# A change to a kernel

A Trainium2 kernel in raw Bass. Each change is traced through the code before it is run; then its result is given, and at the end why.

## The inputs

From the reference program:

~~~python
D_MODEL = 1024
BATCH = 1
SEQ = 1024
DEPTH = 1
CHUNK = 64
GDN_HEADS = 4
GDN_DK = 128
GDN_DV = 128
GDN_CONV = 4
SWA_Q_HEADS = 8
SWA_KV_HEADS = 2
SWA_HEAD_DIM = 64
WINDOW = 128
WIN_CHUNKS = WINDOW // CHUNK
D_MIX = GDN_HEADS * GDN_DV + SWA_Q_HEADS * SWA_HEAD_DIM
GDN_QKV = 2 * GDN_HEADS * GDN_DK + GDN_HEADS * GDN_DV
GDN_Z = GDN_HEADS * GDN_DV
SWA_Q = SWA_Q_HEADS * SWA_HEAD_DIM
SWA_KV = SWA_KV_HEADS * SWA_HEAD_DIM
D_PROJ = GDN_QKV + GDN_Z + 2 * GDN_HEADS + SWA_Q + 2 * SWA_KV
N_GROUPS = 4
EXPERTS_PER_GROUP = 4
N_EXPERTS = N_GROUPS * EXPERTS_PER_GROUP
TOP_K = 2
D_EXPERT = 256
EPS = 1e-6
kernel_name = "hybrid_gdn_swa_sink_hier_moe"
_drawn_inputs = setup_inputs
def setup_inputs(seed: int = 0) -> dict:
    key = jax.random.key(seed)
    ks = jax.random.split(key, 20)
    f32 = jnp.float32
    nrm = lambda k, shape, s: jax.random.normal(k, shape, f32) * s
    dt = jnp.exp(jax.random.uniform(ks[4], (DEPTH, GDN_HEADS), f32, np.log(1e-3), np.log(1e-1)))
    return {
        "x": jax.random.normal(ks[0], (BATCH, SEQ, D_MODEL), f32),
        "attn_norm_g": 1.0 + nrm(ks[1], (DEPTH, D_MODEL), 0.02),
        "w_in": nrm(ks[2], (DEPTH, D_MODEL, D_PROJ), D_MODEL ** -0.5),
        "conv_w": nrm(ks[3], (DEPTH, GDN_CONV, GDN_QKV), GDN_CONV ** -0.5),
        "gdn_a_log": jnp.log(jax.random.uniform(ks[5], (DEPTH, GDN_HEADS), f32, 1.0, 16.0)),
        "gdn_dt_bias": dt + jnp.log(-jnp.expm1(-dt)),
        "gdn_out_norm_g": 1.0 + nrm(ks[6], (DEPTH, GDN_DV), 0.02),
        "swa_q_norm_g": 1.0 + nrm(ks[7], (DEPTH, SWA_HEAD_DIM), 0.02),
        "swa_k_norm_g": 1.0 + nrm(ks[8], (DEPTH, SWA_HEAD_DIM), 0.02),
        "swa_sinks": nrm(ks[9], (DEPTH, SWA_Q_HEADS), 0.5),
        "w_out": nrm(ks[10], (DEPTH, D_MIX, D_MODEL), D_MIX ** -0.5),
        "ffn_norm_g": 1.0 + nrm(ks[11], (DEPTH, D_MODEL), 0.02),
        "w_group": nrm(ks[12], (DEPTH, D_MODEL, N_GROUPS), D_MODEL ** -0.5),
        "b_group": nrm(ks[13], (DEPTH, N_GROUPS), 0.01),
        "w_expert": nrm(ks[14], (DEPTH, D_MODEL, N_EXPERTS), D_MODEL ** -0.5),
        "b_expert": nrm(ks[15], (DEPTH, N_EXPERTS), 0.01),
        "w_gate_up": nrm(ks[16], (DEPTH, N_EXPERTS, D_MODEL, 2 * D_EXPERT), D_MODEL ** -0.5),
        "w_down": nrm(ks[17], (DEPTH, N_EXPERTS, D_EXPERT, D_MODEL), D_EXPERT ** -0.5),
    }
def setup_inputs(seed=0):
    import zlib
    import numpy as np
    out = dict(_drawn_inputs(seed))
    spreads = {}
    factors = {'attn_norm_g': 2.721,
     'gdn_out_norm_g': 13.13,
     'swa_q_norm_g': 8.0,
     'swa_k_norm_g': 8.0,
     'swa_sinks': 8.0,
     'b_group': 64.0,
     'b_expert': 64.0,
     'ffn_norm_g': 8.0}
    for name, (base, spread) in spreads.items():
        noise = np.random.default_rng([zlib.crc32(name.encode()), seed]).standard_normal(out[name].shape)
        drawn = base * np.exp(spread * noise) if base else spread * noise
        out[name] = __import__('jax').numpy.asarray(drawn.astype(out[name].dtype))
    for name, factor in factors.items():
        out[name] = (out[name] * factor).astype(out[name].dtype)
    return out
~~~

## The kernel

This version passes the check below. Parts that the changes do not touch are left out, as marked.

~~~python
from collections import namedtuple
from contextlib import ExitStack
import numpy as np
import concourse.bass as bass
from concourse import mybir
F32 = mybir.dt.float32
I32 = mybir.dt.int32
ALU = mybir.AluOpType
ACT = mybir.ActivationFunctionType
AX_X = mybir.AxisListType.X
P = 128
EPS = 1e-6
OUT_BUFS = 4
D = 1024
T = 1024
NT = T // P
KD = D // P
H = 4
HP = H * P
DPROJ = 2824
QH, KVH, DH = 8, 2, 64
GRP = QH // KVH
CH = 64
QK = (QH + KVH) * DH
# ... lines 25 to 27 left out
TAIL = SV0 + KVH * DH
CHUNKS = [(0, 512), (512, 512), (1024, 512), (1536, 512), (2048, 512), (2560, 264)]
NC_ = len(CHUNKS)
BANK, TURN_BANK = [0, 1, 0, 0, 1, 0], [1, 0, 1]
KW = 4
HALO = KW - 1
GROUPS, EPG, NE, DE = 4, 4, 16, 256
NL = GROUPS + NE
TOPK = 2
SLOT_TILES = (TOPK * T - NE) // P + NE
LEVELS = [2, 4, 8, 16, 32, 64]
RSQRT_MAGIC = 0x5F3759DF
NSMALL = 15
VF, VS, VB, VL = 17, 12, 38, 12
BIG = 1e30
def build(nc, x, attn_norm_g, w_in, conv_w, a_log, dt_bias, out_norm_g, q_norm_g, k_norm_g, sinks,
          w_out, ffn_norm_g, w_group, b_group, w_expert, b_expert, w_gate_up, w_down, out, dbg=None):
    with ExitStack() as ctx:
        def sb(name, shape, dt=F32):
            return ctx.enter_context(nc.sbuf_tensor(name, [P] + shape, dt))
        def sems(names, about=""):
            return namedtuple("Signals", names)(*[ctx.enter_context(nc.semaphore(about + n)) for n in names.split()])
        x_mid = nc.dram_tensor("x_mid", [T, D], F32).ap()
        h_mid = nc.dram_tensor("h_mid", [T, D], F32).ap()
        y_slots = nc.dram_tensor("y_slots", [SLOT_TILES * P, D], F32).ap()
        w_sb = sb("w_sb", [KD, DPROJ])
        wo_sb = sb("wo_sb", [KD, D])
        ident = sb("ident", [P])
        ones = sb("ones", [P])
        upper = sb("upper", [P])
        upper_strict = sb("upper_strict", [P])
        level_mask = sb("level_mask", [1 + len(LEVELS), P])
        gain1 = sb("gain1", [KD])
        gain2 = sb("gain2", [KD])
        cw = sb("cw", [KW, 3 * H])
        rows = sb("rows", [2 * DH + P + 3 * H + QH + NL])
        GQ, GO, DT, AL, SI, BL = np.cumsum([0, 2 * DH, P, H, H, QH]).tolist()
        gqk = rows[:, GQ:GQ + 2 * DH]
        g_out = rows[:, GO:GO + P]
        dtb = rows[:, DT:DT + H]
        neg_a = rows[:, AL:AL + H]
        sink = rows[:, SI:SI + QH]
        b_rt = rows[:, BL:BL + NL]
        w_rt = sb("w_rt", [KD, NL])
        key_mask = sb("key_mask", [P])
        xt = sb("xt", [D])
        hT = sb("hT", [KD, P])
        pqkv = sb("pqkv", [3 * HP])
        tail = sb("tail", [TAIL])
        ci = sb("ci", [3 * H, HALO + P])
        cv = pqkv[:, :].rearrange("p (h n) -> p h n", n=P)
        qkvT = sb("qkvT", [3 * H, P])
        qkn = sb("qkn", [QH + KVH, DH])
        gsz = sb("gsz", [H, P])
        fs = sb("fs", [80])
        kn = sb("kn", [H, P])
        vt = sb("vt", [H, P])
        knT = sb("knT", [H, P])
        ctmp = sb("ctmp", [3 * H, P])
        dT, aT = ctmp[:, 0:H, :], ctmp[:, H:2 * H, :]
        XT = sb("XT", [H, P])
        qkT = sb("qkT", [H, P])
        aTm = sb("aTm", [2, H, P])
        qkg = aTm[:, :, :, :].rearrange("p a h n -> p (a h n)")[:, 0:QK].rearrange("p (h n) -> p h n", n=DH)
        X = sb("X", [H, P])
        Y = sb("Y", [H, P])
        V = sb("V", [H, P])
        S = sb("S", [H, P])
        bs = sb("bs", [112])
        qT = V
        kWin = sb("kWin", [3, CH])
        vWin = sb("vWin", [2, KVH, DH + 1])
        lg = sb("lg", [NT, NL])
        free = w_sb[:, :, :].rearrange("p k n -> p (k n)")
        taken = [0]
        def part(*shape):
            n = int(np.prod(shape))
            a = free[:, taken[0]:taken[0] + n]
            taken[0] += n
            assert taken[0] <= KD * DPROJ
            if len(shape) == 2:
                return a.rearrange("p (a b) -> p a b", a=shape[0])
            if len(shape) == 3:
                return a.rearrange("p (a b c) -> p a b c", a=shape[0], b=shape[1])
            return a
        wgu = [part(KD, 2 * DE) for _ in range(2)]
        wdn = [part(DE // P, D) for _ in range(2)]
        hg = [part(D) for _ in range(2)]
        hgT = [part(KD, P) for _ in range(2)]
        yo = [part(D) for _ in range(2)]
        tnh, glu, gluT = part(DE), part(DE), part(DE // P, P)
        gmax, m1, m2, sump, gate1, gate2, seen = [part(NT) for _ in range(7)]
        og, es, e1, e2 = [part(NT, GROUPS) for _ in range(4)]
        ex = part(NT * GROUPS + NT)
        prod, pick1, pick2, both_picks = [part(NT, GROUPS, EPG) for _ in range(4)]
        run, slot = part(NT + 1, NE), part(NT, NE)
        over = part(NE, NT)
        tiles_of, tiles_to, base = part(NE), part(NE), part(NE)
        slots = part(TOPK * NT)
        slots_i, mod_i, div_i = [part(TOPK * NT).bitcast(I32) for _ in range(3)]
        mod_f, div_f = part(TOPK * NT), part(TOPK * NT)
        iota_i = part(P).bitcast(I32)
        iota_f, tok_f = part(P), part(NT)
        step_f = part(NT)
        past = part(SLOT_TILES + 1, NE)
        texp_f, texp = part(SLOT_TILES + 1), part(SLOT_TILES + 1).bitcast(I32)
        used = part(1).bitcast(I32)
        idx = part(SLOT_TILES + 1).bitcast(I32)
        hot_mod = [hgT[u // 8].rearrange("p k n -> p (k n)")[:, (u % 8) * P:(u % 8 + 1) * P] for u in range(TOPK * NT)]
        hot_div = yo[0][:, 0:TOPK * NT * 32].rearrange("p (u m) -> p u m", m=32)
        out_a, out_b = [[wgu[b][:, 2 * i:2 * i + 2, :].rearrange("p k n -> p (k n)") for i in range(OUT_BUFS)]
                        for b in range(2)]
        x_all = wo_sb
        y_mix = sb("y_mix", [D])
        sc = sb("sc", [QH, P])
        pT = sb("pT", [QH, P])
        xr = sc[:, :, :].rearrange("p h n -> p (h n)")
        yT, hT2, r, o, o2, kd = pT, pT, vt, X, Y, kn
        pm = [ctx.enter_context(nc.psum_tensor(f"pm{i}", [P, 512], F32)) for i in range(8)]
        def heads(bank, n=P):
            return bank[:, 0:4 * n].rearrange("p (h n) -> p h n", h=4)
        def wide(ap4, n=P):
            return ap4.unsqueeze(2).broadcast_to([P, ap4.shape[1], n])
        L = sems("gain1_loaded consts_loaded ident_made masks_made weights_ready state_zeroed dve_consts x_loaded xr_loaded mid_stored masked")
        w_loaded = [ctx.enter_context(nc.semaphore(f"w_loaded{c}")) for c in range(NC_)]
        wo_loaded = ctx.enter_context(nc.semaphore("wo_loaded"))
        F = sems("ssx_ready h_scaled h_turned hT_ready chunk_done chunk_copied turned ci_copied halo_ready conv_step"
                 " conv_done tanh_ready qkvT_ready sq_ready swa_squared swa_gained qkn_ready u_ready"
                 " exp_ready ln_ready la_ready tz_ready hz_ready gsz_ready front_step scale_step")
        B = sems("kv_turned small_done gi_done kn_ready vt_ready kn_turned knT_ready diff_ready dT_exp dT_ready"
                 " eg_ready kk_done qk_done aT_ready qkT_ready aTm_ready xT0_ready x0_turned x0_copied y_done"
                 " y_copied z_done zt_done x_updated xT_updated ks_done r_ready v0_done v_ready o2_done kd_ready s_done s_updated"
                 " o_ready o_squared ya_ready swa_turned qT_ready kWin_ready kOld_ready vOld_ready vWin_ready scores_done"
                 " top_found sc_ready p_ready p_turned pT_ready pv_done sink_in sink_exp yb_ready y_turned yT_ready out_done"
                 " xm_ready ss2_ready hm_ready hm_turned hT2_ready logits_done lg_ready back_step late_step")
        R = sems("iotas route_step exp_in exp_out picks counts hots idx_summed idx_ready ready", "route_")
        M = sems("turned hT_ready gu_done tanh_ready glu_step glu_ready glu_turned gluT_ready down_done"
                 " y0_ready y1_ready half_summed summed", "slots_")
        gathered, w1_loaded, w2_loaded, y_stored = [
            [ctx.enter_context(nc.semaphore(f"{n}{b}")) for b in range(2)]
            for n in "gathered w1_loaded w2_loaded y_stored".split()]
        a_loaded, b_loaded = [[ctx.enter_context(nc.semaphore(f"{n}{b}")) for b in range(OUT_BUFS)]
                              for n in ("a_loaded", "b_loaded")]
        x_all_loaded = ctx.enter_context(nc.semaphore("x_all_loaded"))
        out_stored = ctx.enter_context(nc.semaphore("out_stored"))
        def run_slots(eng, step, last):
            step(0, 0, 0)
            with eng.Fori(0, SLOT_TILES // 2 - 1) as u:
                step(2 * u + 1, 1, u)
                step(2 * u + 2, 0, u + 1)
            step(SLOT_TILES - 2, 1, SLOT_TILES // 2 - 1)
            step(SLOT_TILES - 1, 0, SLOT_TILES // 2)
            last()
        block = ctx.enter_context(nc.Block())
        def later(t):
            return not isinstance(t, int) or t > 0
        def run_tiles(start, front, body, late, eng):
            start(0)
            front(0)
            body(0, 1, None, 2)
            with eng.Fori(1, NT - 2) as i:
                body(i, i + 1, i - 1, i + 2)
            body(NT - 2, NT - 1, NT - 3, None)
            body(NT - 1, None, NT - 2, None)
            late(NT - 1)
        @block.sync
        def _(sp):
            def col(ap1, n):
                return ap1.rearrange("(k p) -> p k", p=P)
            small = [
                (gain2[:, :], ffn_norm_g[0].rearrange("(k p) -> p k", p=P)),
            ]
            small += [(cw[:, j, :], conv_w[0, j].rearrange("(k p) -> p k", p=P)) for j in range(KW)]
            small += [
                (gqk[:, 0:DH], q_norm_g.broadcast_to([P, DH])),
                (gqk[:, DH:2 * DH], k_norm_g.broadcast_to([P, DH])),
                (g_out, out_norm_g.broadcast_to([P, P])),
                (dtb, dt_bias.broadcast_to([P, H])),
                (neg_a, a_log.broadcast_to([P, H])),
                (sink, sinks.broadcast_to([P, QH])),
                (b_rt[:, 0:GROUPS], b_group.broadcast_to([P, GROUPS])),
                (b_rt[:, GROUPS:NL], b_expert.broadcast_to([P, NE])),
                (w_rt[:, :, 0:GROUPS], w_group[0].rearrange("(k p) n -> p k n", p=P)),
                (w_rt[:, :, GROUPS:NL], w_expert[0].rearrange("(k p) n -> p k n", p=P)),
            ]
            sp.dma_start(xt[:, :], x[0, 0:P, :]).then_inc(L.x_loaded, 16)
            def load_w(c):
                c0, n = CHUNKS[c]
                sp.dma_start(w_sb[:, :, c0:c0 + n],
                             w_in[0, :, c0:c0 + n].rearrange("(k p) n -> p k n", p=P)).then_inc(w_loaded[c], 16)
            sp.dma_start(gain1[:, :], attn_norm_g[0].rearrange("(k p) -> p k", p=P),
                         allow_slow_non_contiguous=True).then_inc(L.gain1_loaded, 16)
            load_w(0)
            for dst, src in small:
                sp.dma_start(dst, src, allow_slow_non_contiguous=True).then_inc(L.consts_loaded, 16)
            def load_rest(t):
                load_w(1)
                load_w(2)
                load_x(1)
                for c in range(3, NC_):
                    load_w(c)
                sp.dma_start(wo_sb[:, :, :], w_out[0].rearrange("(k p) n -> p k n", p=P)).then_inc(wo_loaded, 16)
            def load_x(t):
                if later(t):
                    sp.wait_ge(F.h_turned, t)
                    sp.dma_start(xt[:, :], x[0, bass.ts(t, P), :]).then_inc(L.x_loaded, 16)
            def store(t):
                sp.wait_ge(B.xm_ready, 2 * t + 2)
                sp.dma_start(x_mid[bass.ts(t, P), :], xr).then_inc(L.mid_stored, 16)
                sp.wait_ge(B.hm_ready, t + 1)
                sp.dma_start(h_mid[bass.ts(t, P), :], y_mix[:, :]).then_inc(L.mid_stored, 16)
            def body(t, nx, pv, nn):
                if nn is not None:
                    load_x(nn)
                if pv is not None:
                    store(pv)
                sp.wait_ge(B.p_turned, t + 1)
                sp.dma_start(xr, x[0, bass.ts(t, P), :]).then_inc(L.xr_loaded, 16)
            run_tiles(lambda t: None, load_rest, body, store, sp)
            sp.wait_ge(L.mid_stored, 32 * NT)
            sp.dma_start(x_all[:, :, :], x_mid.rearrange("(t p) d -> p t d", p=P)).then_inc(x_all_loaded, 16)
            def load_w1(m, b):
                e = sp.value_load(texp[0:1, bass.ds(m, 1)], min_val=0, max_val=NE - 1)
                if not isinstance(m, int) or m > 1:
                    sp.wait_ge(M.gu_done, m - 1)
                sp.dma_start(wgu[b], w_gate_up[0, bass.ds(e, 1)].rearrange("o (k p) n -> p (o k) n", p=P)).then_inc(w1_loaded[b], 16)
            def load_w2(m, b):
                e = sp.value_load(texp[0:1, bass.ds(m, 1)], min_val=0, max_val=NE - 1)
                if not isinstance(m, int) or m > 1:
                    sp.wait_ge(M.down_done, 2 * m - 2)
                sp.dma_start(wdn[b], w_down[0, bass.ds(e, 1)].rearrange("o (k p) n -> p (o k) n", p=P)).then_inc(w2_loaded[b], 16)
            def store_y(m, b):
                sp.wait_ge(M.y0_ready, m + 1)
                sp.wait_ge(M.y1_ready, m + 1)
                sp.dma_start(y_slots[bass.ts(m, P), :], yo[b]).then_inc(y_stored[b], 16)
            sp.wait_ge(R.ready, 1)
            load_w1(0, 0)
            load_w2(0, 0)
            load_w1(1, 1)
            load_w2(1, 1)
            load_w1(2, 0)
            with sp.Fori(0, SLOT_TILES // 2 - 1) as u:
                load_w1(2 * u + 3, 1)
                load_w2(2 * u + 2, 0)
                store_y(2 * u, 0)
                load_w1(2 * u + 4, 0)
                load_w2(2 * u + 3, 1)
                store_y(2 * u + 1, 1)
            load_w2(SLOT_TILES - 1, 0)
            for m in range(SLOT_TILES - 3, SLOT_TILES):
                store_y(m, m % 2)
            for b in range(2):
                sp.wait_ge(y_stored[b], 16 * ((SLOT_TILES + 1 - b) // 2))
            for t in range(NT):
                sp.wait_ge(M.summed, t + 1)
                sp.dma_start(out[0, t * P:(t + 1) * P, :], x_all[:, t, :]).then_inc(out_stored, 16)
            sp.wait_ge(out_stored, 16 * NT)
        @block.tensor
        def _(pe):
            def mm(o_, l_, r_, start=True, stop=True):
                return pe.matmul(o_, lhsT=l_, rhs=r_, start=start, stop=stop, skip_group_check=True)
            def turn(o_, in_):
                return pe.transpose(o_, in_, ident[:, :])
            def turn_h(t):
                pe.wait_ge(F.h_scaled, t + 1)
                if not isinstance(t, int) or t:
                    pe.wait_ge(F.chunk_copied, 6 * t)
                for k in range(KD):
                    ins = turn(pm[k // 4][:, (k % 4) * P:(k % 4 + 1) * P], xt[:, k * P:(k + 1) * P])
                ins.then_inc(F.h_turned, 1)
            def project(t, c):
                c0, n = CHUNKS[c]
                if c < 2:
                    pe.wait_ge(F.hT_ready, 2 * t + 2)
                elif c == 2:
                    pe.wait_ge(F.chunk_copied, 6 * t + 1)
                elif c < 5:
                    pe.wait_ge(F.ci_copied, 3 * t + c - 1)
                else:
                    pe.wait_ge(F.chunk_copied, 6 * t + 4)
                if isinstance(t, int) and t == 0:
                    pe.wait_ge(w_loaded[c], 16)
                for k in range(KD):
                    ins = mm(pm[BANK[c]][:, 0:n], hT[:, k, :], w_sb[:, k, c0:c0 + n], k == 0, k == KD - 1)
                ins.then_inc(F.chunk_done, 1)
            def turn_qkv(t, j):
                if j < 2:
                    pe.wait_ge(F.chunk_copied, 6 * t + j + 2)
                else:
                    pe.wait_ge(F.chunk_copied, 6 * t + 3)
                    pe.wait_ge(F.ci_copied, 3 * t + 1)
                for h in range(H):
                    ins = turn(pm[TURN_BANK[j]][:, h * P:(h + 1) * P], pqkv[:, (H * j + h) * P:(H * j + h + 1) * P])
                ins.then_inc(F.turned, 1)
            def start(t):
                turn_h(t)
                project(t, 0)
            def front(t):
                for c in range(1, 3):
                    project(t, c)
                for j in range(3):
                    turn_qkv(t, j)
                for c in range(3, NC_):
                    project(t, c)
                start(1)
            def turn_y(t):
                pe.wait_ge(B.ya_ready, t + 1)
                pe.wait_ge(B.yb_ready, t + 1)
                for k in range(KD):
                    ins = turn(pm[6 + k // 4][:, (k % 4) * P:(k % 4 + 1) * P], y_mix[:, k * P:(k + 1) * P])
                ins.then_inc(B.y_turned, 1)
            def out_half(t, n):
                pe.wait_ge(B.yT_ready, t + 1)
                if isinstance(t, int) and t == 0:
                    pe.wait_ge(wo_loaded, 16)
                for k in range(KD):
                    ins = mm(pm[6 + n][:, :], yT[:, k, :], wo_sb[:, k, n * 512:(n + 1) * 512], k == 0, k == KD - 1)
                ins.then_inc(B.out_done, 1)
            def turn_hm(t):
                pe.wait_ge(B.hm_ready, t + 1)
                for k in range(KD):
                    ins = turn(pm[6 + k // 4][:, (k % 4) * P:(k % 4 + 1) * P], y_mix[:, k * P:(k + 1) * P])
                ins.then_inc(B.hm_turned, 1)
            def logits(t):
                pe.wait_ge(B.hT2_ready, 2 * t + 2)
                for k in range(KD):
                    ins = mm(pm[6][:, 0:NL], hT2[:, k, :], w_rt[:, k, :], k == 0, k == KD - 1)
                ins.then_inc(B.logits_done, 1)
            def late(t):
                turn_y(t)
                out_half(t, 0)
                out_half(t, 1)
                turn_hm(t)
                logits(t)
            def body(t, nx, pv, nn):
                if not later(t):
                    pe.wait_ge(L.masks_made, 1)
                    pe.wait_ge(L.consts_loaded, 16 * NSMALL)
                def ahead(c):
                    if nx is not None:
                        project(nx, c)
                if pv is not None:
                    turn_y(pv)
                ahead(1)
                pe.wait_ge(F.qkvT_ready, t + 1)
                if later(t):
                    pe.wait_ge(B.xT_updated, 6 * t)
                    pe.wait_ge(B.v_ready, t)
                    pe.wait_ge(B.o_ready, t)
                    pe.wait_ge(B.s_updated, t)
                for h in range(H):
                    turn(pm[2][:, h * P:(h + 1) * P], qkvT[:, H + h, :])
                for h in range(H):
                    ins = turn(pm[3][:, h * P:(h + 1) * P], qkvT[:, 2 * H + h, :])
                ins.then_inc(B.kv_turned, 1)
                pe.wait_ge(F.la_ready, t + 1)
                la = fs[:, 20:20 + H]
                for h in range(H):
                    ins = mm(pm[5][:, h * P:(h + 1) * P], la[:, h:h + 1].broadcast_to([P, P]), upper[:, :])
                ins.then_inc(B.gi_done, 1)
                mm(pm[4][:, 8:8 + H], upper[:, :], la)
                mm(pm[4][:, 12:12 + H], ones[:, :], la)
                pe.wait_ge(F.sq_ready, t + 1)
                for h in range(2 * H):
                    ins = mm(pm[4][:, h:h + 1], ctmp[:, h, :], ones[:, 0:1])
                ins.then_inc(B.small_done, 1)
                if pv is not None:
                    out_half(pv, 0)
                pe.wait_ge(B.kn_ready, t + 1)
                for h in range(H):
                    ins = turn(pm[2][:, h * P:(h + 1) * P], kn[:, h, :])
                ins.then_inc(B.kn_turned, 1)
                if pv is not None:
                    out_half(pv, 1)
                pe.wait_ge(B.knT_ready, t + 1)
                pe.wait_ge(B.vt_ready, t + 1)
                for h in range(H):
                    ins = mm(pm[3][:, h * P:(h + 1) * P], knT[:, h, :], knT[:, h, :])
                ins.then_inc(B.kk_done, 1)
                pe.wait_ge(B.diff_ready, t + 1)
                for h in range(H):
                    ins = mm(pm[5][:, h * P:(h + 1) * P], knT[:, h, :], qkvT[:, h, :])
                ins.then_inc(B.qk_done, 1)
                ahead(2)
                pe.wait_ge(B.xT0_ready, t + 1)
                for h in range(H):
                    ins = turn(pm[2][:, h * P:(h + 1) * P], XT[:, h, :])
                ins.then_inc(B.x0_turned, 1)
                if pv is not None:
                    turn_hm(pv)
                pe.wait_ge(B.x0_copied, t + 1)
                n = len(LEVELS)
                for l in range(n):
                    pe.wait_ge(B.aTm_ready, 6 * t + l + 1)
                    if l:
                        pe.wait_ge(B.x_updated, 5 * t + l)
                    else:
                        pe.wait_ge(B.aT_ready, t + 1)
                    for h in range(H):
                        ins = mm(pm[3][:, h * P:(h + 1) * P], aTm[:, l % 2, h, :], X[:, h, :])
                    ins.then_inc(B.y_done, 1)
                    if l == 0:
                        if later(t):
                            pe.wait_ge(B.s_updated, t)
                        for h in range(H):
                            ins = mm(pm[4][:, h * P:(h + 1) * P], knT[:, h, :], S[:, h, :])
                        ins.then_inc(B.ks_done, 1)
                        if pv is not None:
                            logits(pv)
                    elif l == 1 and nx is not None:
                        for j in range(3):
                            turn_qkv(nx, j)
                    elif l == 2:
                        pe.wait_ge(F.qkn_ready, t + 1)
                        if later(t):
                            pe.wait_ge(B.lg_ready, t)
                        for g in range(GRP):
                            turn(pm[6][:, g * P:(g + 1) * P],
                                 qkn[:, KVH * g:KVH * g + KVH, :].rearrange("p h d -> p (h d)"))
                        turn(pm[7][:, 0:P], qkn[:, QH:QH + KVH, :].rearrange("p h d -> p (h d)")).then_inc(B.swa_turned, 1)
                    elif l == 3:
                        ahead(3)
                    elif l == 4:
                        ahead(4)
                    elif l == 5:
                        pe.wait_ge(B.p_ready, t + 1)
                        for h in range(QH):
                            ins = turn(pm[6 + h // 4][:, (h % 4) * P:(h % 4 + 1) * P], sc[:, h, :])
                        ins.then_inc(B.p_turned, 1)
                        ahead(5)
                    pe.wait_ge(B.y_copied, 6 * t + l + 1)
                    if l:
                        pe.wait_ge(B.xT_updated, 6 * t + l)
                    if l < n - 1:
                        for h in range(H):
                            ins = mm(pm[2][:, h * P:(h + 1) * P], XT[:, h, :], Y[:, h, :])
                    else:
# ... lines 465 to 520 left out
            pe.wait_ge(R.ready, 1)
            n_used = pe.value_load(used[0:1, 0:1], min_val=0, max_val=SLOT_TILES)
            def if_used(m, products, nothing):
                if isinstance(m, int) and m < NE:
                    products()
                    return
                with pe.If(n_used > m):
                    products()
                with pe.Else():
                    nothing()
            def turn_rows(m, b, u):
                pe.wait_ge(gathered[b], 16 * u + 16)
                if later(m):
                    pe.wait_ge(M.hT_ready, 2 * m)
                for k in range(KD):
                    ins = turn(pm[k // 4][:, (k % 4) * P:(k % 4 + 1) * P], hg[b][:, k * P:(k + 1) * P])
                ins.then_inc(M.turned, 1)
            def gate_up(m, b, u):
                pe.wait_ge(M.hT_ready, 2 * m + 2)
                pe.wait_ge(w1_loaded[b], 16 * u + 16)
                def products():
                    for k in range(KD):
                        ins = mm(pm[2 + b][:, :], hgT[b][:, k, :], wgu[b][:, k, :], k == 0, k == KD - 1)
                    ins.then_inc(M.gu_done, 1)
                def nothing():
                    mm(pm[2 + b][:, 0:4], ident[:, :], ident[:, 0:4]).then_inc(M.gu_done, 1)
                if_used(m, products, nothing)
            def down(m, b, u):
                pe.wait_ge(M.glu_ready, m + 1)
                for k in range(DE // P):
                    ins = turn(pm[4][:, k * P:(k + 1) * P], glu[:, k * P:(k + 1) * P])
                ins.then_inc(M.glu_turned, 1)
                pe.wait_ge(w2_loaded[b], 16 * u + 16)
                if later(m):
                    pe.wait_ge(M.y0_ready, m)
                    pe.wait_ge(M.y1_ready, m)
                pe.wait_ge(M.gluT_ready, m + 1)
                def products():
                    for n in range(2):
                        for k in range(DE // P):
                            ins = mm(pm[6 + n][:, :], gluT[:, k, :], wdn[b][:, k, n * 512:(n + 1) * 512], k == 0,
                                     k == DE // P - 1)
                        ins.then_inc(M.down_done, 1)
                def nothing():
                    for n in range(2):
                        mm(pm[6 + n][:, 0:4], ident[:, :], ident[:, 0:4]).then_inc(M.down_done, 1)
                if_used(m, products, nothing)
            def step(m, b, u):
                if not isinstance(m, int) or m < SLOT_TILES - 1:
                    turn_rows(m + 1, 1 - b, u + b)
                gate_up(m, b, u)
                if later(m):
                    down(m - 1, 1 - b, u - 1 + b)
            turn_rows(0, 0, 0)
            run_slots(pe, step, lambda: down(SLOT_TILES - 1, 0, SLOT_TILES // 2))
        @block.scalar
        def _(act):
            def square_x(t):
                act.wait_ge(L.x_loaded, 16 * t + 16)
                act.activation(pT[:, :, :], xt[:, :].rearrange("p (k n) -> p k n", n=P), ACT.Square,
                               accum_out=fs[:, 0:1]).then_inc(F.ssx_ready, 1)
            def copy_chunk(t, c):
                c0, n = CHUNKS[c]
                act.wait_ge(F.chunk_done, 6 * t + c + 1)
                dst = pqkv[:, c0:c0 + n] if c < 3 else tail[:, c0 - 3 * HP:c0 - 3 * HP + n]
                if c == 3 and later(t):
                    act.wait_ge(F.gsz_ready, t)
                    act.wait_ge(F.qkn_ready, t)
                    act.wait_ge(F.la_ready, t)
                    act.wait_ge(B.vWin_ready, t)
                act.activation(dst, pm[BANK[c]][:, 0:n], ACT.Copy).then_inc(F.chunk_copied, 1)
            def copy_ci(t, j):
                act.wait_ge(F.turned, 3 * t + j + 1)
                if j == 0:
                    act.wait_ge(F.halo_ready, t + 1)
                act.activation(ci[:, H * j:H * j + H, HALO:HALO + P], heads(pm[TURN_BANK[j]]), ACT.Copy).then_inc(F.ci_copied, 1)
            def gates(t):
                act.wait_ge(F.u_ready, t + 1)
                act.activation(fs[:, 12:12 + H], fs[:, 8:8 + H], ACT.Exp).then_inc(F.exp_ready, 1)
                act.wait_ge(F.exp_ready, t + 1)
                act.activation(fs[:, 16:16 + H], fs[:, 12:12 + H], ACT.Ln, bias=1.0).then_inc(F.ln_ready, 1)
                act.activation(fs[:, 24:24 + H], tail[:, BE0:BE0 + H], ACT.Tanh, scale=0.5)
                if later(t):
                    act.wait_ge(B.ya_ready, t)
                act.activation(gsz[:, :, :], tail[:, Z0:Z0 + HP].rearrange("p (h n) -> p h n", h=H), ACT.Tanh,
                               scale=0.5).then_inc(F.tz_ready, 1)
            def swa_squares(t):
                act.wait_ge(F.chunk_copied, 6 * t + 6)
                if later(t):
                    act.wait_ge(B.xT_updated, 6 * t)
                act.activation(qkg, tail[:, SQ0:SQ0 + QK].rearrange("p (h n) -> p h n", n=DH),
                               ACT.Square).then_inc(F.swa_squared, 1)
            def silu(t):
                act.wait_ge(F.conv_done, t + 1)
                act.activation(ctmp[:, :, :], cv[:, :, :], ACT.Tanh).then_inc(F.tanh_ready, 1)
            def squares(t):
                act.wait_ge(F.qkvT_ready, t + 1)
                act.activation(ctmp[:, 0:2 * H, :], qkvT[:, 0:2 * H, :], ACT.Square).then_inc(F.sq_ready, 1)
# ... lines 619 to 633 left out
            def copy_yT(t):
                act.wait_ge(B.y_turned, t + 1)
                act.activation(yT[:, 0:4, :], heads(pm[6]), ACT.Copy)
                act.activation(yT[:, 4:8, :], heads(pm[7]), ACT.Copy).then_inc(B.yT_ready, 1)
            def square_xm(t):
                act.wait_ge(B.xm_ready, 2 * t + 2)
                act.activation(y_mix[:, :], xr, ACT.Square, accum_out=bs[:, 88:89]).then_inc(B.ss2_ready, 1)
            def late(t):
                copy_yT(t)
                square_xm(t)
            def body(t, nx, pv, nn):
                def ahead(c):
                    if nx is not None:
                        copy_chunk(nx, c)
# ... lines 648 to 663 left out
                for l in range(len(LEVELS)):
                    act.wait_ge(B.y_done, 6 * t + l + 1)
                    act.activation(Y[:, :, :], heads(pm[3]), ACT.Copy).then_inc(B.y_copied, 1)
                    if l == 1 and nx is not None:
                        for j in range(3):
                            copy_ci(nx, j)
# ... lines 670 to 698 left out
            def step(m, b, u):
                act.wait_ge(M.gu_done, m + 1)
                if later(m):
                    act.wait_ge(M.glu_ready, m)
                act.activation(tnh, pm[2 + b][:, 0:DE], ACT.Tanh, scale=0.5).then_inc(M.tanh_ready, 1)
                if later(m):
                    copy_out(m - 1, 1 - b, u - 1 + b)
            def copy_out(m, b, u):
                act.wait_ge(M.down_done, 2 * m + 2)
                if not isinstance(u, int) or u > 0:
                    act.wait_ge(y_stored[b], 16 * u)
                act.activation(yo[b][:, 512:], pm[7][:, :], ACT.Copy).then_inc(M.y1_ready, 1)
            run_slots(act, step, lambda: copy_out(SLOT_TILES - 1, 0, SLOT_TILES // 2))
        @block.vector
        def _(v):
            def stepper(sem, t, per):
                count = [0]
                def step(ins):
                    count[0] += 1
                    ins.then_inc(sem, 1)
                    v.wait_ge(sem, per * t + count[0])
                return step, count
            def rsqrt(step, y, a, tmp, src, scale):
                step(v.tensor_scalar(a, src, scale, EPS, ALU.mult, ALU.add))
                step(v.tensor_scalar(y.bitcast(I32), a.bitcast(I32), 1, None, ALU.logical_shift_right))
                step(v.tensor_scalar(y.bitcast(I32), y.bitcast(I32), -1, RSQRT_MAGIC, ALU.mult, ALU.add))
                for _i in range(3):
                    step(v.tensor_tensor(tmp, y, y, ALU.mult))
                    step(v.scalar_tensor_tensor(tmp, tmp, -0.5, a, ALU.mult, ALU.mult))
                    step(v.scalar_tensor_tensor(y, tmp, 1.5, y, ALU.add, ALU.mult))
            class Front:
                def __init__(self, t):
                    self.t = t
                    self.step, self.count = stepper(F.front_step, t, VF)
                    self.scale_step, self.scale_count = stepper(F.scale_step, t, VS)
                def scale_x(self):
                    v.wait_ge(F.ssx_ready, self.t + 1)
                    rsqrt(self.scale_step, fs[:, 1:2], fs[:, 2:3], fs[:, 3:4], fs[:, 0:1], 1.0 / D)
                    v.tensor_scalar(xt[:, :], xt[:, :], fs[:, 1:2], None, ALU.mult).then_inc(F.h_scaled, 1)
                    assert self.scale_count[0] == VS, self.scale_count
                def copy_hT(self):
                    v.wait_ge(F.h_turned, self.t + 1)
                    if not later(self.t):
                        v.wait_ge(L.gain1_loaded, 16)
                    for b in range(2):
                        v.tensor_tensor(hT[:, 4 * b:4 * b + 4, :], heads(pm[b]), wide(gain1[:, 4 * b:4 * b + 4]),
                                        ALU.mult).then_inc(F.hT_ready, 1)
                def gate_inputs(self):
                    v.wait_ge(F.chunk_copied, 6 * self.t + 5)
                    self.step(v.tensor_tensor(fs[:, 4:8], tail[:, AL0:AL0 + H], dtb, ALU.add))
                    self.step(v.tensor_scalar(fs[:, 12:16], fs[:, 4:8], 0.0, None, ALU.max))
                    v.scalar_tensor_tensor(fs[:, 8:12], fs[:, 12:16], -2.0, fs[:, 4:8], ALU.mult,
                                           ALU.add).then_inc(F.u_ready, 1)
                def gate_outputs(self):
                    v.wait_ge(F.ln_ready, self.t + 1)
                    self.step(v.tensor_scalar(fs[:, 4:8], fs[:, 4:8], 0.0, None, ALU.max))
                    self.step(v.tensor_tensor(fs[:, 16:20], fs[:, 16:20], fs[:, 4:8], ALU.add))
                    v.wait_ge(F.tz_ready, self.t + 1)
                    v.tensor_tensor(fs[:, 20:24], fs[:, 16:20], neg_a, ALU.mult)
                    v.tensor_scalar(fs[:, 28:32], fs[:, 24:28], 0.5, 0.5, ALU.mult, ALU.add).then_inc(F.la_ready, 1)
                    v.wait_ge(F.hz_ready, self.t + 1)
                    v.scalar_tensor_tensor(gsz[:, :, :], gsz[:, :, :], 1.0,
                                           tail[:, Z0:Z0 + HP].rearrange("p (h n) -> p h n", h=H),
                                           ALU.add, ALU.mult).then_inc(F.gsz_ready, 1)
                def attention_norm(self):
                    v.wait_ge(F.swa_squared, self.t + 1)
                    self.step(v.tensor_reduce(fs[:, 32:42], qkg[:, :, :], AX_X, ALU.add))
                    rsqrt(self.step, fs[:, 42:52], fs[:, 52:62], fs[:, 62:72], fs[:, 32:42], 1.0 / DH)
                    v.wait_ge(F.swa_gained, self.t + 1)
                    v.tensor_tensor(qkn[:, 0:QH, :].rearrange("p (g kv) n -> p kv g n", kv=KVH),
                                    tail[:, SQ0:SK0].rearrange("p (kv g n) -> p kv g n", kv=KVH, g=GRP),
                                    fs[:, 42:42 + QH].rearrange("p (kv g) -> p kv g", kv=KVH).unsqueeze(3)
                                    .broadcast_to([P, KVH, GRP, DH]), ALU.mult)
                    v.tensor_tensor(qkn[:, QH:, :], tail[:, SK0:SV0].rearrange("p (h n) -> p h n", n=DH),
                                    wide(fs[:, 42 + QH:52], DH), ALU.mult).then_inc(F.qkn_ready, 1)
                def silu(self):
                    v.wait_ge(F.tanh_ready, self.t + 1)
                    v.scalar_tensor_tensor(qkvT[:, :, :], ctmp[:, :, :], 1.0, cv[:, :, :], ALU.add,
                                           ALU.mult).then_inc(F.qkvT_ready, 1)
            def start(t):
                f = Front(t)
                f.scale_x()
                f.copy_hT()
# ... lines 782 to 799 left out
            class Late:
                def __init__(self, t):
                    self.t = t
                    self.step, self.count = stepper(B.late_step, t, VL)
                def add_x(self, n):
                    if n == 0:
                        v.wait_ge(L.xr_loaded, 16 * self.t + 16)
                    v.wait_ge(B.out_done, 2 * self.t + n + 1)
                    v.tensor_tensor(xr[:, 512 * n:512 * n + 512], xr[:, 512 * n:512 * n + 512], pm[6 + n][:, :],
                                    ALU.add).then_inc(B.xm_ready, 1)
                def norm(self):
                    v.wait_ge(B.ss2_ready, self.t + 1)
                    rsqrt(self.step, bs[:, 89:90], bs[:, 90:91], bs[:, 91:92], bs[:, 88:89], 1.0 / D)
                    v.tensor_scalar(y_mix[:, :], xr, bs[:, 89:90], None, ALU.mult).then_inc(B.hm_ready, 1)
                    assert self.count[0] == VL, self.count
                def copy_hT2(self):
                    v.wait_ge(B.hm_turned, self.t + 1)
                    for b in range(2):
                        v.tensor_tensor(hT2[:, 4 * b:4 * b + 4, :], heads(pm[6 + b]), wide(gain2[:, 4 * b:4 * b + 4]),
                                        ALU.mult).then_inc(B.hT2_ready, 1)
                def copy_logits(self):
                    v.wait_ge(B.logits_done, self.t + 1)
                    v.tensor_tensor(lg[:, bass.ds(self.t, 1), :], pm[6][:, 0:NL].unsqueeze(1), b_rt.unsqueeze(1),
                                    ALU.add).then_inc(B.lg_ready, 1)
            def late(t):
                f = Late(t)
                f.add_x(0)
                f.add_x(1)
                f.norm()
                f.copy_hT2()
                f.copy_logits()
            def body(t, nx_, pv_, nn_):
# ... lines 832 to 837 left out
                def mask_a(l):
                    if l > 1:
                        v.wait_ge(B.y_done, 6 * t + l - 1)
                    v.tensor_tensor(aTm[:, l % 2, :, :], aT[:, :, :],
                                    level_mask[:, l + 1:l + 2, :].broadcast_to([P, H, P]), ALU.mult).then_inc(B.aTm_ready, 1)
# ... lines 843 to 873 left out
                for l in range(len(LEVELS)):
                    if l == 3 and nn:
                        nn.scale_x()
                    v.wait_ge(B.z_done, 6 * t + l + 1)
# ... lines 878 to 893 left out
                    if l == 2:
# ... lines 895 to 898 left out
                        for kv in range(KVH):
                            src = heads(pm[6 + kv])
                            if not later(t):
                                v.tensor_tensor(sc[:, 4 * kv:4 * kv + 4, :], src,
                                                key_mask[:, None, :].broadcast_to([P, GRP, P]),
                                                ALU.add).then_inc(L.masked, 1)
                                v.wait_ge(L.masked, kv + 1)
                                src = sc[:, 4 * kv:4 * kv + 4, :]
                            ins = v.tensor_reduce(top[:, 4 * kv:4 * kv + 4], src, AX_X, ALU.max)
                        ins.then_inc(B.top_found, 1)
                        v.wait_ge(B.top_found, t + 1)
                        step(v.tensor_tensor(top, top, sink, ALU.max))
                        for kv in range(KVH):
                            src = sc[:, 4 * kv:4 * kv + 4, :] if not later(t) else heads(pm[6 + kv])
                            v.tensor_tensor(sc[:, 4 * kv:4 * kv + 4, :], src, wide(top[:, 4 * kv:4 * kv + 4]),
                                            ALU.subtract)
                        v.tensor_tensor(bs[:, 48:56], sink, top, ALU.subtract).then_inc(B.sc_ready, 1)
# ... lines 916 to 956 left out
            step, count = stepper(R.route_step, 0, 0)
            def tt(dst, a, b, op):
                step(v.tensor_tensor(dst, a, b, op))
            def over_last(ap2, n):
                return ap2.unsqueeze(len(ap2.shape)).broadcast_to(list(ap2.shape) + [n])
            def first_only(hot):
                step(v.tensor_copy(seen, hot[:, :, 0]))
                for i in range(1, hot.shape[2]):
                    tt(hot[:, :, i], hot[:, :, i], seen, ALU.is_gt)
                    tt(seen, seen, hot[:, :, i], ALU.max)
# ... lines 967 to 990 left out
            step(v.memset(run[:, 0, :], 0.0))
            tot = pm[0][:, P:2 * P].rearrange("p (t e) -> p t e", e=NE)
            for t in range(NT):
                tt(run[:, t + 1, :], tot[:, t, :], run[:, t, :], ALU.add)
            tt(slot, pm[0][:, 0:P].rearrange("p (t e) -> p t e", e=NE), run[:, 0:NT, :], ALU.add)
            tt(over, over_last(run[:, NT, :], NT), step_f.unsqueeze(1).broadcast_to([P, NE, NT]), ALU.is_gt)
            step(v.tensor_reduce(tiles_of, over, AX_X, ALU.add))
            step(v.tensor_tensor_scan(tiles_to, ones[:, 0:NE], tiles_of, 0.0, ALU.mult, ALU.add))
            tt(base, tiles_to, tiles_of, ALU.subtract)
            step(v.scalar_tensor_tensor(slot, base.unsqueeze(1).broadcast_to([P, NT, NE]), float(P), slot,
                                        ALU.mult, ALU.add))
            for c, pick in enumerate((pick1, pick2)):
                tt(prod, pick, slot.rearrange("p t (g e) -> p t g e", g=GROUPS), ALU.mult)
                step(v.tensor_reduce(slots[:, c * NT:(c + 1) * NT], prod.rearrange("p t g e -> p t (g e)"), AX_X, ALU.add))
            tt(past[0:1], tiles_to[0:1].unsqueeze(1).broadcast_to([1, SLOT_TILES + 1, NE]),
               over_last(iota_f[0:1, 0:SLOT_TILES + 1], NE), ALU.is_le)
            step(v.tensor_reduce(texp_f[0:1], past[0:1], AX_X, ALU.add))
            step(v.tensor_scalar(texp_f[0:1], texp_f[0:1], float(NE - 1), None, ALU.min))
            step(v.tensor_copy(texp[0:1], texp_f[0:1]))
            step(v.tensor_copy(used[0:1], tiles_to[0:1, NE - 1:NE]))
            step(v.tensor_copy(slots_i, slots))
            step(v.tensor_scalar(mod_i, slots_i, P - 1, None, ALU.bitwise_and))
# ... lines 1013 to 1021 left out
            def copy_rows(m, b, u):
                v.wait_ge(M.turned, m + 1)
                for n in range(2):
                    if n == 0 and (not isinstance(m, int) or m > 1):
                        v.wait_ge(M.gu_done, m - 1)
                    v.tensor_tensor(hgT[b][:, 4 * n:4 * n + 4, :], heads(pm[n]), wide(gain2[:, 4 * n:4 * n + 4]),
                                    ALU.mult).then_inc(M.hT_ready, 1)
            def swiglu(m, b, u):
                v.wait_ge(M.tanh_ready, m + 1)
                if later(m):
                    v.wait_ge(M.glu_turned, m)
                v.scalar_tensor_tensor(tnh, tnh, 1.0, pm[2 + b][:, 0:DE], ALU.add, ALU.mult).then_inc(M.glu_step, 1)
                v.wait_ge(M.glu_step, m + 1)
                v.scalar_tensor_tensor(glu, tnh, 0.5, pm[2 + b][:, DE:2 * DE], ALU.mult, ALU.mult).then_inc(M.glu_ready, 1)
            def copy_out(m, b, u):
                v.wait_ge(M.glu_turned, m + 1)
                v.tensor_copy(gluT, pm[4][:, 0:DE].rearrange("p (k n) -> p k n", n=P)).then_inc(M.gluT_ready, 1)
                v.wait_ge(M.down_done, 2 * m + 1)
                if not isinstance(u, int) or u > 0:
                    v.wait_ge(y_stored[b], 16 * u)
                v.tensor_copy(yo[b][:, 0:512], pm[6][:, :]).then_inc(M.y0_ready, 1)
            def step_m(m, b, u):
                if not isinstance(m, int) or m < SLOT_TILES - 1:
                    copy_rows(m + 1, 1 - b, u + b)
                if later(m):
                    copy_out(m - 1, 1 - b, u - 1 + b)
                swiglu(m, b, u)
            copy_rows(0, 0, 0)
            run_slots(v, step_m, lambda: copy_out(SLOT_TILES - 1, 0, SLOT_TILES // 2))
            v.wait_ge(x_all_loaded, 16)
            for t in range(NT):
# ... lines 1053 to 1061 left out
        def _(g):
            made = ctx.enter_context(nc.semaphore("pool_made"))
            count = [0]
            def step(ins):
                count[0] += 1
                ins.then_inc(made, 1)
                g.wait_ge(made, count[0])
            def select(m, pattern, base, cm, op=ALU.is_ge, fill=0.0):
                step(g.affine_select(out=m, in_=m, pattern=pattern, compare_op=op, fill=fill, base=base,
                                     channel_multiplier=cm))
# ... lines 1072 to 1094 left out
            g.wait_ge(L.dve_consts, 1)
            def copy(dst, src):
                p, n = src.start_partition(), src.shape
                one = ones[p:p + n[0], 0:1] if len(n) == 2 else ones[p:p + n[0], 0:1].unsqueeze(2)
                return g.tensor_tensor(dst, src, one.broadcast_to(list(n)), ALU.mult)
            def halo(t):
                if later(t):
                    g.wait_ge(F.conv_done, t)
                copy(ci[:, :, 0:HALO], ci[:, :, P:P + HALO]).then_inc(F.halo_ready, 1)
# ... lines 1104 to 1116 left out
            def front_tail(t):
                g.wait_ge(F.swa_squared, t + 1)
                qk_in = tail[:, SQ0:SQ0 + QK].rearrange("p (h n) -> p h n", n=DH)
                g.tensor_tensor(qk_in[:, 0:QH, :], qk_in[:, 0:QH, :],
                                gqk[:, None, 0:DH].broadcast_to([P, QH, DH]), ALU.mult)
                g.tensor_tensor(qk_in[:, QH:, :], qk_in[:, QH:, :],
                                gqk[:, None, DH:2 * DH].broadcast_to([P, KVH, DH]), ALU.mult).then_inc(F.swa_gained, 1)
                z = tail[:, Z0:Z0 + HP].rearrange("p (h n) -> p h n", h=H)
                g.wait_ge(F.tz_ready, t + 1)
                g.tensor_tensor(z, z, g_out[:, None, :].broadcast_to([P, H, P]), ALU.mult).then_inc(F.hz_ready, 1)
            def front(t):
                halo(t)
                conv(t)
                front_tail(t)
            def body(t, nx, pv, nn):
# ... lines 1132 to 1146 left out
                if nx is not None:
                    halo(nx)
                    conv(nx)
                    front_tail(nx)
            run_tiles(lambda t: None, front, body, lambda t: None, g)
            g.wait_ge(B.lg_ready, NT)
            step(g.iota(iota_i, [[1, P]], base=0, channel_multiplier=0))
# ... lines 1154 to 1159 left out
            g.wait_ge(R.idx_ready, 1)
            for m in range(SLOT_TILES):
                if m > 1:
                    g.wait_ge(M.turned, m - 1)
                g.indirect_dma_start(hg[m % 2], None, h_mid,
                                     bass.IndirectOffsetOnAxis(idx[:, m:m + 1], 0)).then_inc(gathered[m % 2], 16)
            for b in range(2):
                g.wait_ge(y_stored[b], 16 * ((SLOT_TILES + 1 - b) // 2))
            for t in range(NT):
                i = t % OUT_BUFS
                if t >= OUT_BUFS:
                    g.wait_ge(M.summed, t - OUT_BUFS + 1)
                g.indirect_dma_start(out_a[i], None, y_slots,
                                     bass.IndirectOffsetOnAxis(slots_i[:, t:t + 1], 0)).then_inc(a_loaded[i], 16)
                g.indirect_dma_start(out_b[i], None, y_slots,
                                     bass.IndirectOffsetOnAxis(slots_i[:, NT + t:NT + t + 1], 0)).then_inc(b_loaded[i], 16)
_INS = ["x", "attn_norm_g", "w_in", "conv_w", "gdn_a_log", "gdn_dt_bias", "gdn_out_norm_g", "swa_q_norm_g",
        "swa_k_norm_g", "swa_sinks", "w_out", "ffn_norm_g", "w_group", "b_group", "w_expert", "b_expert",
        "w_gate_up", "w_down"]
def kernel(**inputs):
    import concourse.bacc as bacc
    from concourse.bass_utils import run_bass_kernel_spmd
    nc = bacc.Bacc("TRN2", target_bir_lowering=False, num_devices=1)
    arrays, args = {}, []
    for name in _INS:
        a = np.ascontiguousarray(inputs[name])
        arrays[f"in_{name}"] = a
        args.append(nc.dram_tensor(f"in_{name}", a.shape, mybir.dt.from_np(a.dtype), kind="ExternalInput").ap())
    out = nc.dram_tensor("out", [1, T, D], F32, kind="ExternalOutput").ap()
    build(nc, *args, out)
    return run_bass_kernel_spmd(nc, [arrays], core_ids=[0]).results[0]["out"]
~~~

## The check

Each version is built for the chip and then run in the instruction-level simulator with its race detector on. The run must end, and the outputs must be finite and agree with the reference within bounds. A version can fail by a data race, a semaphore race, a deadlock, NaN or inf, wrong values, a read of memory that it has not written, or a refusal by the build. The simulator fills memory that was never written with NaN and refuses most reads of bytes that still belong to an earlier tile. The race detector takes semaphore waits and drains, with what follows from them, as order. Queue order serves between TensorE's matmuls and transposes, except in the row-tile case below; on another engine it does not order a compute instruction's write after an earlier compute instruction's read, whatever the distance. It also counts as data races, when nothing orders them, two engines on one PSUM bank and 32-partition quadrant, reads included; two matmuls from different row tiles of one tiling mode into one bank and quadrant; and two Pool instructions in which different Q7 cores both read or both write the same 16 partitions, the cores being counted from each operand's start partition. A wait on an engine's compute instruction covers its earlier compute instructions. Most reads of SBUF or PSUM bytes last written under another tensor's name are refused, padding included.

## Change 1, to the kernel above

~~~diff
--- before.py
+++ after.py
@@ -246,21 +246,38 @@
             run_tiles(lambda t: None, load_rest, body, store, sp)
             sp.wait_ge(L.mid_stored, 32 * NT)
             sp.dma_start(x_all[:, :, :], x_mid.rearrange("(t p) d -> p t d", p=P)).then_inc(x_all_loaded, 16)
+            def if_used(m, whole, sign):
+                if isinstance(m, int) and m < NE:
+                    whole()
+                    return
+                with sp.If(n_used > m):
+                    whole()
+                with sp.Else():
+                    sign()
             def load_w1(m, b):
                 e = sp.value_load(texp[0:1, bass.ds(m, 1)], min_val=0, max_val=NE - 1)
                 if not isinstance(m, int) or m > 1:
                     sp.wait_ge(M.gu_done, m - 1)
-                sp.dma_start(wgu[b], w_gate_up[0, bass.ds(e, 1)].rearrange("o (k p) n -> p (o k) n", p=P)).then_inc(w1_loaded[b], 16)
+                if_used(m,
+                        lambda: sp.dma_start(wgu[b], w_gate_up[0, bass.ds(e, 1)].rearrange(
+                            "o (k p) n -> p (o k) n", p=P)).then_inc(w1_loaded[b], 16),
+                        lambda: sp.dma_start(wgu[b][0:1, 0, :], w_gate_up[0, 0, 0:1, :]).then_inc(w1_loaded[b], 16))
             def load_w2(m, b):
                 e = sp.value_load(texp[0:1, bass.ds(m, 1)], min_val=0, max_val=NE - 1)
                 if not isinstance(m, int) or m > 1:
                     sp.wait_ge(M.down_done, 2 * m - 2)
-                sp.dma_start(wdn[b], w_down[0, bass.ds(e, 1)].rearrange("o (k p) n -> p (o k) n", p=P)).then_inc(w2_loaded[b], 16)
+                if_used(m,
+                        lambda: sp.dma_start(wdn[b], w_down[0, bass.ds(e, 1)].rearrange("o (k p) n -> p (o k) n", p=P)).then_inc(w2_loaded[b], 16),
+                        lambda: sp.dma_start(wdn[b][0:1, 0, :], w_down[0, 0, 0:1, :]).then_inc(w2_loaded[b], 16))
             def store_y(m, b):
                 sp.wait_ge(M.y0_ready, m + 1)
                 sp.wait_ge(M.y1_ready, m + 1)
-                sp.dma_start(y_slots[bass.ts(m, P), :], yo[b]).then_inc(y_stored[b], 16)
+                if_used(m,
+                        lambda: sp.dma_start(y_slots[bass.ts(m, P), :], yo[b]).then_inc(y_stored[b], 16),
+                        lambda: sp.dma_start(y_slots[(SLOT_TILES - 1) * P:(SLOT_TILES - 1) * P + 1, :],
+                                             yo[b][0:1, :]).then_inc(y_stored[b], 16))
             sp.wait_ge(R.ready, 1)
+            n_used = sp.value_load(used[0:1, 0:1], min_val=0, max_val=SLOT_TILES)
             load_w1(0, 0)
             load_w2(0, 0)
             load_w1(1, 1)
~~~

### Trace

1. The hunks, all in the sync engine's block.
 a. A new `if_used(m, whole, sign)`: `whole()` for a Python integer below `NE`, otherwise `sp.If(n_used > m)` with an `Else`.
 b. `load_w1` puts its DMA in `whole`. Its `sign` moves `w_gate_up[0, 0, 0:1, :]` into `wgu[b][0:1, 0, :]`, adding 16 to `w1_loaded[b]`.
 c. `load_w2` does likewise with `w_down[0, 0, 0:1, :]` into `wdn[b][0:1, 0, :]` and `w2_loaded[b]`.
 d. `store_y`: its `sign` moves `yo[b][0:1, :]` into one row of `y_slots`, row `(SLOT_TILES - 1) * P`, adding 16 to `y_stored[b]`.
 e. After `sp.wait_ge(R.ready, 1)`, `n_used` is loaded from `used[0:1, 0:1]`.

2. Constants. `SLOT_TILES = (2*1024 - 16)//128 + 16` = 15 + 16 = 31, so slots are 0 to 30 and the shared row is 30*128 = 3840. `run_slots` and the sync loop use `Fori(0, 14)`, u from 0 to 13. In the loop `load_w1` covers slots 3 to 30, `load_w2` 2 to 29 and `store_y` 0 to 27. After it come `load_w2(30, 0)` and stores 28, 29 and 30.

3. Is the unconditional path right for integers below 16? There are 2048 assignments, and each tile holds 128, so at least 16 tiles are used whatever the split. The integer calls below 16 are 0, 1 and 2, all used.

4. Is `n_used` bound before use and written before the read? It is assigned ahead of `load_w1(0, 0)`, the first call of any closure that reads it. The bytes are written by `step(v.tensor_copy(used[0:1], tiles_to[0:1, NE - 1:NE]))`, under the same name. PE loads the same word after `pe.wait_ge(R.ready, 1)`; the sync engine does so after its own wait on `R.ready`. The increment of `R.ready` lies in lines left out. The `texp` load that the sync engine already made there depends on it too, and `texp` is written one step earlier. Nothing printed separates the two.

5. Shapes and legality. `wgu[b]` is [128, 8, 512], so `[0:1, 0, :]` is [1, 512], against `w_gate_up[0, 0, 0:1, :]`, [1, 512]. `wdn[b]` is [128, 2, 1024], so its slice is [1, 1024], against [1, 1024]. `yo[b][0:1, :]` is [1, 1024], against one row of `y_slots`. Row 3840 lies inside 3968 rows. All are F32 SBUF and DRAM transfers.

6. Do the counts still match? Each branch has one DMA with an increment of 16 on the same semaphore, so `16 * u + 16` on PE and `16 * u` on ScalarE and VectorE are met by the same slot as before. A one-row transfer runs on few DMA engines, yet by the Trainium skill's DMA page the full 16 still means that all data has landed. No wait count changes.

7. Can a small weight load collide with an earlier access of its buffer? For m = 20 it waits `M.gu_done >= 19`, which is gate_up(18), the previous reader of `wgu[0]`. gate_up(18) itself waited for `w1_loaded[0]` of slot 18, in both PE branches, since the wait precedes `if_used`. Hence write 18, read 18 and write 20 are in order. For `wdn`, `M.down_done >= 38` covers both halves of slot 18, and down(18) waited on `w2_loaded`. This closes with `pe.wait_ge(w2_loaded[b], 16 * u + 16)` outside the branch.

8. Does a used slot ever see a one-row weight? PE tests the same `n_used > m`, so products run only where the sync engine took `whole`. In an unused slot PE uses `ident` for its four columns. The stale PSUM columns were written by earlier used slots, as at least 16 exist.

9. Missing rows of `y_slots`: rows of unused slots are no longer written. The final gathers read rows named by `slots_i`, which lie in used tiles because `base` counts `tiles_of`. Row 3840 is a real destination only if `n_used` is 31, and then no `sign` store runs. So no unwritten row is read and no value is overwritten.

10. Do two `sign` stores write one row without an order? For unused m and m + 1 both write row 3840 of `y_slots`. Take `n_used` = 24, slots 26 and 27, u = 13. Store 26 issues after `M.y0_ready >= 27` and `M.y1_ready >= 27`, and will raise `y_stored[0]`. Next on the queue: `load_w1(30, 0)` waits `M.gu_done >= 29`, `load_w2(29, 1)` waits `M.down_done >= 56`, and store 27 waits `y0_ready` and `y1_ready >= 28`.

11. Does any of those waits imply that store 26 has landed? Its completion is seen through `y_stored[0] >= 16 * 14`. The copies into `yo[0]` that wait for it are those of slot 28: `copy_out(28, 0, 14)`, on ScalarE and VectorE.
 - `y0_ready >= 28` is copy_out(27), which waits `y_stored[1] >= 16 * 13`, the store of slot 25.
 - `gu_done >= 29` is gate_up(28). The VectorE work needed is copy_rows(28), ahead of copy_out(28); ScalarE's Tanh for slot 28 follows gate_up(28).
 - `down_done >= 56` is down(27), whose wait is `y0_ready >= 27` and `y1_ready >= 27`.
 All of these reach back to store 25 at the latest. Store 26 and store 27 are therefore unordered.

12. Does the queue itself order them? Both are sync-engine DMAs. The Trainium skill says that two DMAs through the same engine and queue are not ordered in their writes; only a wait on the first one's full completion semaphore is. Here the two use different semaphores, `y_stored[0]` and `y_stored[1]`. Equal parity is safe: store 28 follows copy_out(28), which waited for store 26. Before the change each slot had its own 128 rows, so no such pair existed.

13. Is the pair reached by this input? It needs two consecutive unused slots, that is `n_used` at most 29. `n_used` is the sum over 16 experts of the count divided by 128, rounded up. It equals 16 plus the padding in whole tiles; with about half a tile of padding per expert it is near 24. A value of 30 or 31 would need nearly every expert to spill a very few tokens into a fresh tile. Unused slots from roughly 24 to 30 give several consecutive pairs; the trailing stores 28, 29 and 30 alone give two, with no weight load between them.

14. Other candidates. The output gathers land in `wgu` memory after both `y_stored` counts are complete, 16 * 16 and 16 * 15, and the small loads were awaited by PE before those stores. Deadlock is absent because each branch increments what the other does.

15. Weighing. The single fault is the shared dump row: consecutive unused slots write row 3840 from two DMAs whose completion nothing connects. Values would survive, since that row is never gathered, so the forecast is a write-write race in DRAM. The remaining doubt is whether the detector treats same-queue DMA writes as ordered, and whether the routing leaves two unused slots.

Verdict before the run: it fails with a data race (chance of passing: 22 in 100).

### Result

The version failed with a data race.

~~~text
RaceCondition: Single-core race (core 0)
WRITE(y_slots) without proper synchronization with prior op WRITE(y_slots) that updates y_stored1 to 192, but this WRITE only waited on y_stored1 >= 176. Both are SDMA packets (numbered per (queue, engine) ring, over the whole run, in the order their producers registered them): prior is packets on HWDGE queue of SP (qSPDynamicHW) engines 0 (#132 on engine 0); current is packets on HWDGE queue of SP (qSPDynamicHW) engines 0 (#135 on engine 0): same ring (engine 0), but no packet from #132 up to (not including) #135 carries DMB or WB, and a bit on the later packet itself orders nothing before it [cut]
Prior Instruction I-371 :  SP DMACopy out=[dt.float32@y_slots_set+3932160:[[1024, 1], [1, 1024]]] in=[dt.float32@w_sb_set+17408:[[22592, 1], [1, 1024]]] queue=qSPDynamicHW mode=Copy oob_is_err=True cce_op=AluOpType.bypass single_packet=False ant_dge_precooked=True  update:S[y_stored1]+=16
Current Instruction I-305 :  SP DMACopy out=[dt.float32@y_slots_set+3932160:[[1024, 1], [1, 1024]]] in=[dt.float32@w_sb_set+16384:[[22592, 1], [1, 1024]]] queue=qSPDynamicHW mode=Copy oob_is_err=True cce_op=AluOpType.bypass single_packet=False ant_dge_precooked=True  update:S[y_stored0]+=16
~~~

## Trying a fix

Steps 10 to 12 found it. Prior I-371 is slot 23 (`y_stored1` to 192 = 16 * 12), current I-305 slot 24, ordered only after 176, slot 21's store. Offset 3932160 = 3840 * 1024, the shared row. A repair needs a separate row per slot.

~~~diff
--- before.py
+++ after.py
@@ -275,5 +275,5 @@
                 if_used(m,
                         lambda: sp.dma_start(y_slots[bass.ts(m, P), :], yo[b]).then_inc(y_stored[b], 16),
-                        lambda: sp.dma_start(y_slots[(SLOT_TILES - 1) * P:(SLOT_TILES - 1) * P + 1, :],
+                        lambda: sp.dma_start(y_slots[bass.ds(P * m, 1), :],
                                              yo[b][0:1, :]).then_inc(y_stored[b], 16))
             sp.wait_ge(R.ready, 1)
~~~

Each unused slot now writes row `P * m`, the first of its own 128 rows, so no two stores share bytes. No gather names that row, and the one-row DMA and its 16 stay, so no count moves. The small weight loads use `wgu` and `wdn` behind PE's waits. The remaining risks are the build's handling of `bass.ds(P * m, 1)` and a fault in slots 25 to 30 or the final gathers that the stopped run never reached. Chance of passing: 90 in 100.

The patched version passed the check.

The run confirms that a row of its own for each unused slot cures the fault; the patched version was not run on a chip. No wait is added, and the one-row stores and small weight loads stay. "A repair needs a separate row per slot" is too strong: waiting for the previous slot's full store count before each small store would also serve. The build took `bass.ds(P * m, 1)`, and slots 25 to 30 and the final gathers passed.

## Why change 1 failed

The deciding rule comes from the Trainium skill's DMA page: two DMAs on one queue are not ordered in their writes, and being on one queue is no substitute for a wait for the first one's full completion semaphore. Before the change no order was needed, because each slot's store had its own 128 rows of `y_slots`.

On a chip (not run) the row's bytes could be mixed. The code gathers only rows of used tiles, and row 3840 is one only with 31 used tiles, when no `sign` store runs. The output would be unharmed.

The trace in hindsight. The forecast was right, and steps 10 to 12 decided it. Their example pair, 26 and 27, has the shape of the reported pair with the parities exchanged. Step 4 left the increment of `R.ready` to lines left out, and the passing run of the patched version bears its reading out. Step 13 estimated `n_used` "near 24"; slot 23 took the small store, so `n_used` is at most 23 in this run. The result settles both doubts of step 15: queue order did not count, and consecutive unused slots occur.

To carry over. When a change sends skipped iterations' DMA stores to one shared dump location, check that each such store is issued after a wait, direct or through other engines, that covers the previous one's full completion count, or give each store bytes of its own. The waits on alternating semaphores here order only every second store, and the shared queue does not order a write after an earlier write.
